# A change to a kernel

A Trainium2 kernel in Tile. Each change is traced through the code before it is run; then its result is given, and at the end why.

## The inputs

From the reference program:

~~~python
D_MODEL = 1024
BATCH = 1
SEQ = 512
DEPTH = 1
MIX_WIDTH = D_MODEL
HEAD_DIM = 64
A_WIDTH = D_MODEL // 4
B_WIDTH = D_MODEL // 2
C_WIDTH = D_MODEL // 4
A_HEADS = A_WIDTH // HEAD_DIM
B_HEADS = B_WIDTH // HEAD_DIM
C_GROUPS = C_WIDTH // HEAD_DIM
IN_COLS = 2 * A_WIDTH + 3 * B_WIDTH + 2 * C_WIDTH
CHUNK = 128
MOBA_BLOCK = 256
MOBA_TOPK = 3
Q_BLK = 64
CONV_WIDTH = 31
MEM_LEN = 256
X_HEADS = 4
X_HEAD_DIM = D_MODEL // X_HEADS
D_FF = 4 * D_MODEL
EPS = 1e-6
kernel_name = "hymba_style_gmlp_moba_conformer_hybrid"
_drawn_inputs = setup_inputs
def setup_inputs(seed: int = 0) -> dict:
    key = jax.random.key(seed)
    ks = jax.random.split(key, 24)
    f32 = jnp.float32
    L = DEPTH
    def nrm(k, shape, scale):
        return jax.random.normal(k, shape, f32) * scale
    def gain(k, shape):
        return 1.0 + 0.05 * jax.random.normal(k, shape, f32)
    return {
        "x": nrm(ks[0], (BATCH, SEQ, D_MODEL), 1.0),
        "mem": nrm(ks[1], (BATCH, MEM_LEN, D_MODEL), 1.0),
        "pre_mix_g": gain(ks[2], (L, D_MODEL)),
        "w_in": nrm(ks[3], (L, D_MODEL, IN_COLS), D_MODEL ** -0.5),
        "gate_ln_g": gain(ks[4], (L, A_WIDTH)),
        "gate_ln_b": nrm(ks[5], (L, A_WIDTH), 0.02),
        "w_s": nrm(ks[6], (L, A_HEADS, CHUNK, CHUNK), CHUNK ** -0.5),
        "b_s": nrm(ks[7], (L, A_HEADS, CHUNK), 0.02),
        "w_dw": nrm(ks[8], (L, CONV_WIDTH, C_WIDTH), CONV_WIDTH ** -0.5),
        "b_dw": nrm(ks[9], (L, C_WIDTH), 0.02),
        "conv_gn_g": gain(ks[10], (L, C_WIDTH)),
        "conv_gn_b": nrm(ks[11], (L, C_WIDTH), 0.02),
        "w_out": nrm(ks[12], (L, MIX_WIDTH, D_MODEL), MIX_WIDTH ** -0.5),
        "post_mix_g": gain(ks[13], (L, D_MODEL)),
        "pre_x_g": gain(ks[14], (L, D_MODEL)),
        "mem_g": gain(ks[15], (L, D_MODEL)),
        "w_xq": nrm(ks[16], (L, D_MODEL, D_MODEL), D_MODEL ** -0.5),
        "w_xkv": nrm(ks[17], (L, D_MODEL, 2 * D_MODEL), D_MODEL ** -0.5),
        "w_xo": nrm(ks[18], (L, D_MODEL, D_MODEL), D_MODEL ** -0.5),
        "post_x_g": gain(ks[19], (L, D_MODEL)),
        "pre_ffn_g": gain(ks[20], (L, D_MODEL)),
        "w_ff1": nrm(ks[21], (L, D_MODEL, D_FF), D_MODEL ** -0.5),
        "w_ff2": nrm(ks[22], (L, D_FF, D_MODEL), D_FF ** -0.5),
        "post_ffn_g": gain(ks[23], (L, D_MODEL)),
    }
def setup_inputs(seed=0):
    import zlib
    import numpy as np
    out = dict(_drawn_inputs(seed))
    spreads = {}
    factors = {'gate_ln_g': 3.277, 'gate_ln_b': 6.839, 'b_s': 5.301, 'b_dw': 2.715, 'conv_gn_b': 5.599}
    for name, (base, spread) in spreads.items():
        noise = np.random.default_rng([zlib.crc32(name.encode()), seed]).standard_normal(out[name].shape)
        drawn = base * np.exp(spread * noise) if base else spread * noise
        out[name] = __import__('jax').numpy.asarray(drawn.astype(out[name].dtype))
    for name, factor in factors.items():
        out[name] = (out[name] * factor).astype(out[name].dtype)
    return out
~~~

## The kernel

This version passes the check below. Parts that the changes do not touch are left out, as marked.

~~~python
import math
from contextlib import ExitStack, nullcontext
import concourse.bass as bass
import concourse.tile as tile
from concourse import mybir
from concourse.masks import make_identity
from concourse._compat import with_exitstack
F32 = mybir.dt.float32
FR = mybir.dt.float32r
AF = mybir.ActivationFunctionType
ALU = mybir.AluOpType
AX = mybir.AxisListType
PSUM = bass.MemoryType.PSUM
P = 128
D = 1024
S = 512
NT = S // P
NK = D // P
M = 256
FF = 4 * D
NF = FF // P
EPS = 1e-6
BH = 8
XH = 4
CONV = 31
MASKED = 1e30
URGENT = 500
WARM = 24
MEM_AT = 1
@with_exitstack
def trunk(ctx: ExitStack, tc: tile.TileContext, a: dict, out: bass.AP):
    nc = tc.nc
    def pool(name, bufs, **kw):
        return ctx.enter_context(tc.tile_pool(name=name, bufs=bufs, **kw))
    const = pool("const", 1)
    gains = pool("gains", 2)
    raws = pool("raws", 3)
    whalf = pool("whalf", 8)
    xts = pool("xts", 4)
    feats = pool("feats", 24)
    kvs = pool("kvs", 16)
    tmps = pool("tmps", 12)
    pts = pool("pts", 2)
    vpool = pool("vpool", 1)
    ypads = pool("ypads", 2)
    psum = pool("psum", 8, space=PSUM)
    uid = [0]
    def nm(s):
        uid[0] += 1
        return f"{s}_{uid[0]}"
    def bank():
        return psum.tile([P, 512], F32, tag="ps", name=nm("ps"))
    def feat(dt=FR):
        return feats.tile([P, 512], dt, tag="feat", name=nm("feat"))
    def kvt(dt=FR):
        return kvs.tile([P, 512], dt, tag="kvt", name=nm("kvt"))
    def tmp(dt=F32):
        return tmps.tile([P, 512], dt, tag="tmp", name=nm("tmp"))
    SLOTS = 64
    fixed = const.tile([P, NT * D + P + 144 + 512 + 8 * SLOTS], F32, name="fixed")
    x_sb = fixed[:, 0:NT * D].rearrange("p (t d) -> p t d", t=NT)
    ident = fixed[:, NT * D:NT * D + P]
    misc = fixed[:, NT * D + P:NT * D + P + 144]
    dist = fixed[:, NT * D + P + 144:NT * D + P + 144 + 512]
    slot = [0]
    def sm(n=1):
        o = NT * D + P + 144 + 512 + 8 * (slot[0] % SLOTS)
        slot[0] += 1
        return fixed[:, o:o + n]
    HALF = [slice(0, 512), slice(512, 1024)]
    def take(gen, amount):
        got = 0.0
        while got < amount:
            step = next(gen, None)
            if not step:
                return
            got += step
    def drain(gen):
        for _ in gen:
            pass
    ENGINES = {mybir.EngineType.PE, mybir.EngineType.Activation, mybir.EngineType.DVE, mybir.EngineType.Pool,
               mybir.EngineType.SP}
    in_order = [True]
    def ahead(n):
        return nullcontext() if in_order[0] else tc.high_priority(n)
    def split(hi, lo, src, scale=None):
        nc.scalar.activation(hi, src, AF.Copy, scale=1.0 if scale is None else scale)
        if scale is None:
            nc.vector.tensor_tensor(out=lo, in0=src, in1=hi.bitcast(F32), op=ALU.subtract)
        else:
            nc.vector.scalar_tensor_tensor(out=lo, in0=src, scalar=scale, in1=hi.bitcast(F32),
                                           op0=ALU.mult, op1=ALU.subtract)
    def mm3(ps, lh, ll, rh, rl, start, stop):
        nc.tensor.matmul(ps, lhsT=lh, rhs=rl, start=start, stop=False)
        nc.tensor.matmul(ps, lhsT=lh, rhs=rh, start=False, stop=False)
        nc.tensor.matmul(ps, lhsT=ll, rhs=rh, start=False, stop=stop)
    def wload(src):
        raw = raws.tile([P, D], F32, tag="raw", name=nm("raw"))
        with ahead(400):
            nc.sync.dma_start(out=raw, in_=src)
        return raw
    class Weights:
        def __init__(self, raw, eng, tag, scales):
            self.parts = []
            for c, g in zip(HALF, scales):
                hi = whalf.tile([P, 512], FR, tag=tag + "hi", name=nm("hi"))
                lo = whalf.tile([P, 512], FR, tag=tag + "lo", name=nm("lo"))
                with ahead(400):
                    if g is None:
                        nc.scalar.activation(hi, raw[:, c], AF.Copy)
                        eng.tensor_tensor(out=lo, in0=raw[:, c], in1=hi.bitcast(F32), op=ALU.subtract)
                    else:
                        split(hi, lo, raw[:, c], scale=g)
                self.parts.append((hi, lo))
        def cols(self, k):
            hi, lo = self.parts[k // 4]
            c = slice(k % 4 * P, k % 4 * P + P)
            return hi[:, c], lo[:, c]
    def wsplit(raw, eng=nc.vector, tag="w", scales=(None, None)):
        return Weights(raw, eng, tag, scales)
    def wblock(src, eng=nc.vector, tag="w", scales=(None, None)):
        return wsplit(wload(src), eng, tag, scales)
    def gblocks(srcs, gT, tag="w"):
        return [wblock(src, tag=tag, scales=(gT[:, 2 * b:2 * b + 1], gT[:, 2 * b + 1:2 * b + 2]))
                for b, src in enumerate(srcs)]
    make_identity(nc, ident)
    wdw = misc[:, 0:2 * CONV].rearrange("p (i j) -> p i j", i=2)
    cpar = misc[:, 64:70].rearrange("p (n i) -> p n i", n=3)
    neghalf = misc[:, 72:80]
    gT = misc[:, 128:144].rearrange("p (n k) -> p n k", n=2)
    gx, gf = gT[:, 0, :], gT[:, 1, :]
    bsT = misc[:, 80:84]
    nc.gpsimd.memset(neghalf, -0.5)
    def gain(src, queue=nc.sync):
        g = gains.tile([P, D], F32, tag="gain", name=nm("gain"))
        queue.dma_start(out=g, in_=bass.AP(tensor=src.tensor, offset=src.offset, ap=[[0, P], [1, D]]))
        return g
    def rstd(parts):
        v = sm()
        if len(parts) == 2:
            nc.vector.tensor_scalar(out=v, in0=parts[0], scalar1=parts[1], scalar2=EPS,
                                    op0=ALU.add, op1=ALU.add)
        else:
            nc.vector.tensor_scalar(out=v, in0=parts[0], scalar1=EPS, scalar2=None, op0=ALU.add)
        r = sm()
        nc.gpsimd.tensor_tensor(out=r, in0=v, in1=neghalf[:, 0:1], op=ALU.pow)
        return r
    def meansq(h):
        junk = tmp()
        s = sm()
        nc.scalar.activation(junk, h, AF.Square, scale=1.0 / math.sqrt(D), accum_out=s)
        return s
    def urgent(fn):
        def wrapped(*args):
            with ahead(1000):
                return fn(*args)
        return wrapped
    @urgent
    def norm_a(src, g):
        r = rstd([meansq(src[:, c]) for c in HALF])
        xs = []
        for c in HALF:
            xn = tmp()
            nc.vector.scalar_tensor_tensor(out=xn, in0=src[:, c], scalar=r, in1=g[:, c], op0=ALU.mult, op1=ALU.mult)
            xs.append(xn)
        return xs
    def norm_b(xs, dst, tt):
        for half in range(2):
            pt = bank()
            for j in range(4):
                nc.tensor.transpose(out=pt[:, j * P:(j + 1) * P], in_=xs[half][:, j * P:(j + 1) * P], identity=ident)
            hi, lo = dst[half]
            c = slice(tt * P, (tt + 1) * P)
            with ahead(1000):
                split(hi[:, :, c], lo[:, :, c], pt.rearrange("p (j c) -> p j c", j=4))
    def new_xt(n, tag="xt"):
        return [(xts.tile([P, 4, n], FR, tag=tag, name=nm("xh")),
                 xts.tile([P, 4, n], FR, tag=tag, name=nm("xl"))) for _ in range(2)]
    def xk(t, k):
        hi, lo = t[k // 4]
        return hi[:, k % 4, :], lo[:, k % 4, :]
    def natural(t, blocks, banks, nt):
        for b, w in enumerate(blocks):
            w = w()
            for j in range(2):
                hi, lo = w.parts[j]
                lh, ll = xk(t, 2 * b + j)
                for tt in range(nt):
                    c = slice(tt * P, (tt + 1) * P)
                    mm3(banks[tt], lh[:, c], ll[:, c], hi, lo,
                        start=(b == 0 and j == 0), stop=(b == len(blocks) - 1 and j == 1))
                    yield 0.64
    def stationary(t, w, ps, tok=slice(0, S), width=S):
        for k in range(NK):
            rh, rl = xk(t, k)
            mm3(ps, *w.cols(k), rh[:, tok], rl[:, tok], start=(k == 0), stop=(k == NK - 1))
            yield 0.64 * width / 512
    def grouped(t, ws, banks, fs=range(4), tok=slice(0, S), width=S):
        for k in range(NK):
            rh, rl = xk(t, k)
            hi, lo = ws[k // 2].parts[k % 2]
            for f, ps in zip(fs, banks):
                c = slice(f * P, (f + 1) * P)
                mm3(ps[:, tok], hi[:, c], lo[:, c], rh[:, tok], rl[:, tok], start=(k == 0), stop=(k == NK - 1))
                yield 0.64 * width / 512
    xt = new_xt(S)
    banks = [bank() for _ in range(NT)]
    wa = []
    wa_raw = []
    def part_a(*pairs):
        for tt, b in pairs:
            c = slice(tt * P, (tt + 1) * P)
            for j in range(2):
                lh, ll = xk(xt, 2 * b + j)
                mm3(banks[tt], lh[:, c], ll[:, c], *wa[b].parts[j],
                    start=(b == 0 and j == 0), stop=(b == 3 and j == 1))
    with tc.manual_schedule(engines=ENGINES):
        g_row = gains.tile([1, D], F32, tag="g_row", name="g_row", bufs=1)
        nc.scalar.dma_start(out=g_row, in_=a["pre_mix_g"].rearrange("(o d) -> o d", o=1))
        for tt in range(NT):
# ... lines 221 to 223 left out
        ones = const.tile([1, P], F32, name="ones")
# ... lines 225 to 230 left out
        for half in range(2):
            nc.tensor.matmul(g_pre[half], lhsT=ones, rhs=g_row[:, HALF[half]], start=True, stop=True)
        def square(tt):
            return [meansq(x_sb[:, tt, c]) for c in HALF]
        def scale(tt, sq):
            r = rstd(sq)
            xs = []
            for c, g in zip(HALF, g_pre):
                xs.append(tmp())
                nc.vector.scalar_tensor_tensor(out=xs[-1], in0=x_sb[:, tt, c], scalar=r, in1=g,
                                               op0=ALU.mult, op1=ALU.mult)
            return xs
# ... lines 243 to 266 left out
    lngb = const.tile([P, 512], F32, name="lngb")
# ... lines 268 to 277 left out
    wsh = const.tile([P, 512], FR, name="wsh")
    wsl = const.tile([P, 512], FR, name="wsl")
# ... lines 280 to 284 left out
    yt = [None] * 8
    split(wsh, wsl, ws_raw)
    us = const.tile([P, NT, 256], F32, name="us")
    vh = tmps.tile([P, NT, 256], FR, tag="vln", name="vh", bufs=2)
    vl = tmps.tile([P, NT, 256], FR, tag="vln", name="vl", bufs=2)
    for tt in range(NT):
# ... lines 291 to 305 left out
    def conv():
        for i in range(2):
# ... lines 308 to 319 left out
            cs = tmps.tile([P, S], F32, tag="cacc", name=nm("cacc"), bufs=2)
# ... lines 321 to 324 left out
        for tt in range(NT):
# ... lines 326 to 342 left out
    def conv_out(i, xc):
        px = bank()
        for tt in range(NT):
            nc.tensor.transpose(out=px[:, tt * P:(tt + 1) * P], in_=xc[:, tt * P:(tt + 1) * P], identity=ident)
        yc = tmp()
        nc.scalar.activation(yc, px, AF.Silu, scale=cpar[:, 1, i:i + 1], bias=cpar[:, 2, i:i + 1])
        hi, lo = feat(), feat()
        split(hi, lo, yc)
        yt[6 + i] = (hi, lo)
    PACE = 1.2
    def with_conv(gen, every):
        due = 0.0
        for step in gen:
            due += step
            while due >= every:
                due -= every
                next(conv_ops, None)
            yield step
    conv_ops = conv()
    for i in range(2):
# ... lines 363 to 367 left out
        y = ypads.tile([P, S], F32, tag="ypad", name=nm("ypad"))
# ... lines 369 to 387 left out
    banks = [bank() for _ in range(NT)]
# ... lines 389 to 391 left out
        pt = bank()
# ... lines 393 to 395 left out
        hi, lo = feat(), feat()
        split(hi, lo, pt)
        yt[i] = (hi, lo)
    drain(vgen)
    vb = vpool.tile([P, NT, 4 * 4 * 64], FR, name="vb")
    for tt in range(NT):
        v4 = vb[:, tt, :].rearrange("p (n s d) -> p n s d", n=4, s=4)
        hi, lo = v4[:, :, 0:4:3, :], v4[:, :, 1:3, :]
        split(hi, lo, banks[tt].rearrange("p (n e d) -> p n e d", n=4, e=2))
    qk = [None] * 4
    ROWS = [slice(0, 64), slice(64, 128)]
    def make_qk(p):
        pq, pk = bank(), bank()
        yield from stationary(xt, wblock(a["w_q"][p], nc.gpsimd), pq)
        qs, ks = [], []
        for e in range(2):
            c = -0.125 * 2.0 ** (2 * p + e + 1)
            q = feat()
            with tc.high_priority(URGENT):
                split(q[ROWS[e]], q[ROWS[1 - e]], pq[ROWS[e]], scale=c)
            qs.append(q)
        yield from stationary(xt, wblock(a["w_k"][p], nc.gpsimd), pk)
        kls = []
        for e in range(2):
            k, kl = feat(), feat()
            nc.gpsimd.memset(kl[ROWS[1 - e]].bitcast(F32), 0.0)
            with tc.high_priority(URGENT):
                split(k[ROWS[e]], kl[ROWS[e]], pk[ROWS[e]])
                nc.scalar.activation(k[ROWS[1 - e]], pk[ROWS[e]], AF.Copy)
            ks.append(k)
            kls.append(kl)
        qk[p] = (qs, ks, kls)
    mT = new_xt(M, "mt")
    kx = []
    vx = {}
    def memory():
        g_mem = gain(a["mem_g"])
        mem_sb = kvs.tile([P, 2, D], F32, tag="mem", name="mem_sb", bufs=1)
        for mt in range(2):
            nc.sync.dma_start(out=mem_sb[:, mt, :], in_=a["mem"][mt * P:(mt + 1) * P, :])
        return [norm_a(mem_sb[:, mt, :], g_mem) for mt in range(2)]
    def memory_t(xs):
        for mt in range(2):
            norm_b(xs[mt], mT, mt)
            yield 0.9
    def make_kx(pairs):
        for f2 in pairs:
            ps = bank()
            for j in range(2):
                yield from stationary(mT, wblock(a["w_xk"][2 * f2 + j], (nc.gpsimd, nc.vector)[j]), ps[:, j * M:(j + 1) * M], slice(0, M), M)
            hi, lo = kvt(), kvt()
            split(hi, lo, ps)
            kx.append((hi, lo))
    def make_vx(half):
        banks = [bank() for _ in range(2)]
        yield from natural(mT, [lambda b=b: wblock(a["w_xv"][half][b], (nc.gpsimd, nc.vector)[b % 2]) for b in range(4)], banks, 2)
        for mt in range(2):
            hi, lo = kvt(), kvt()
            split(hi, lo, banks[mt])
            vx[mt, half] = (hi, lo)
    def project_0(parts, wb, order, tts, banks):
        for k in order:
            while parts[k] is None:
                yield 0
            lh, ll = parts[k]
            for tt in tts:
                c = slice(tt * P, (tt + 1) * P)
                mm3(banks[tt], lh[:, c], ll[:, c], *wb[k // 2].parts[k % 2],
                    start=(k == order[0]), stop=(k == order[-1]))
                yield 0.64
    def project_1(parts, wb, tt, ps):
        c = slice(tt * P, (tt + 1) * P)
        for k in range(NK):
            lh, ll = parts[k]
            mm3(ps, lh[:, c], ll[:, c], *wb[k // 2].parts[k % 2], start=(k == 0), stop=(k == NK - 1))
            yield 0.64
    @urgent
    def scaled(y, g):
        s = meansq(y)
        t = tmp()
        nc.vector.tensor_tensor(out=t, in0=y, in1=g, op=ALU.mult)
        return s, t
    @urgent
    def add_norm(tt, parts):
        r = rstd([s for s, _ in parts])
        for c, (_, t) in zip(HALF, parts):
            nc.vector.scalar_tensor_tensor(out=x_sb[:, tt, c], in0=t, scalar=r, in1=x_sb[:, tt, c],
                                           op0=ALU.mult, op1=ALU.add)
    @urgent
    def unit_rows(src):
        r = rstd([meansq(src[:, c]) for c in HALF])
        xs = []
        for c in HALF:
            xs.append(tmp())
            nc.vector.tensor_scalar(out=xs[-1], in0=src[:, c], scalar1=r, scalar2=None, op0=ALU.mult)
        return xs
    def project(parts, w, order, g_post, nxt, after, g_next):
        wb = {}
        for k in order:
            if k // 2 not in wb:
                wb[k // 2] = wblock(w[0][k // 2])
        first = []
        for tts in ((0, 1), (2, 3)):
            banks = {tt: bank() for tt in tts}
            yield from project_0(parts, wb, order, tts, banks)
            first += [scaled(banks[tt], g_post[:, HALF[0]]) for tt in tts]
        wb = [wblock(w[1][b]) for b in range(4)]
        xs = []
        for tt in range(NT):
            ps = bank()
            gen = project_1(parts, wb, tt, ps)
            if tt >= 2:
                take(gen, 3.5)
                norm_b(xs[tt - 2], nxt, tt - 2)
            yield from gen
            add_norm(tt, [first[tt], scaled(ps, g_post[:, HALF[1]])])
            xs.append(unit_rows(x_sb[:, tt, :]))
        ws = gblocks(after, g_next, "after")
        outs = [bank() for _ in range(4)]
        gen = grouped(nxt, ws, outs, tok=slice(0, 256), width=256)
        take(gen, 4.5)
        norm_b(xs[2], nxt, 2)
        take(gen, 4.5)
        norm_b(xs[3], nxt, 3)
        drain(gen)
        drain(grouped(nxt, ws, outs, tok=slice(256, 512), width=256))
        nxt_out.append(outs)
    nxt_out = []
    xt2 = new_xt(S)
    g1 = gain(a["post_mix_g"])
    def scores(h):
        p, e = divmod(h, 2)
        qs, ks, kls = qk[p]
        ssum = sm(NT)
        pos = []
        ps_x = bank()
        ps_y = bank()
        ps_z = bank()
        sb_x, sb_y, sb_z = tmp(), tmp(), tmp()
        place = [(ps_y, sb_y, 384), (ps_z, sb_z, 0), (ps_y, sb_y, 0), (ps_x, sb_x, 0)]
        for qt in (3, 2, 0, 1):
            w = (qt + 1) * P
            ps, sb, o = place[qt]
            c = slice(qt * P, (qt + 1) * P)
            nc.tensor.matmul(ps[:, o:o + w], lhsT=qs[e][:, c], rhs=ks[e][:, 0:w], start=True, stop=False)
            nc.tensor.matmul(ps[:, o:o + w], lhsT=qs[e][:, c], rhs=kls[e][:, 0:w], start=False, stop=True)
        with tc.high_priority(URGENT):
            softmax(h, place, ssum)
        return [(sb, o) for _, sb, o in place]
    def softmax(h, place, ssum):
        for qt in (3, 2, 0, 1):
# ... lines 547 to 550 left out
            nc.vector.tensor_tensor_reduce(out=t, in0=dist[:, 512 - w:512], in1=ps[:, o:o + w],
                                           scale=2.0 ** -(h + 1), scalar=3e38, op0=ALU.add, op1=ALU.min,
                                           accum_out=nmax)
            nc.scalar.activation(t, t, AF.Exp, scale=-1.0, bias=nmax, accum_out=ssum[:, qt:qt + 1])
        rs = sm(NT)
        nc.vector.reciprocal(out=rs, in_=ssum)
        for qt in (3, 2, 0, 1):
            w = (qt + 1) * P
            ps, sb, o = place[qt]
            t = sb[:, o:o + w]
            nc.scalar.activation(t, t, AF.Copy, scale=rs[:, qt:qt + 1])
    def probs_t(place):
        ph = pts.tile([P, NT, 512], FR, tag="pT", name=nm("ph"))
        pl = pts.tile([P, NT, 512], FR, tag="pT", name=nm("pl"))
        for qt in (3, 2, 0, 1):
            w = (qt + 1) * P
            sb, o = place[qt]
            pt = bank()
            for kt in range(qt + 1):
                nc.tensor.transpose(out=pt[:, kt * P:(kt + 1) * P], in_=sb[:, o + kt * P:o + (kt + 1) * P],
                                    identity=ident)
            c = slice(qt * P, (qt + 1) * P)
            with tc.high_priority(URGENT):
                split(ph[:, 0:qt + 1, c], pl[:, 0:qt + 1, c], pt[:, 0:w].rearrange("p (k c) -> p k c", c=P))
        return ph, pl
    def attend(h, ph, pl, y):
        po = bank()
        for kt in range(NT):
            for n, pp in enumerate((ph, pl)):
                nc.tensor.matmul(po[:, kt * P:], lhsT=vb[:, kt, h * P:(h + 1) * P], rhs=pp[:, kt, kt * P:],
                                 start=(kt == 0 and n == 0), stop=(kt == NT - 1 and n == 1))
        r, o = ROWS[h % 2], ROWS[1 - h % 2]
        t = tmp()
        with tc.high_priority(URGENT):
            nc.scalar.activation(t[r], po[o], AF.Copy)
            nc.vector.tensor_tensor(out=y[r], in0=po[r], in1=t[r], op=ALU.add)
    mem_x = memory()
    done_qk = [0]
    def filler_work():
        for p in range(1, 4):
            yield from make_qk(p)
            done_qk[0] = p
            if p == MEM_AT:
                yield from memory_t(mem_x)
        yield from make_kx(range(4))
        for half in range(2):
            yield from make_vx(half)
        yield from project(yt, a["w_out"], (0, 1, 6, 7, 2, 3, 4, 5), g1, xt2, [a["w_xq"][0][b] for b in range(4)], gx)
    drain(with_conv(make_qk(0), PACE))
    filler = with_conv(filler_work(), PACE)
    LAG = 4.9
    take(filler, 3)
    place = scores(0)
    take(filler, 2 * LAG)
    yb = None
    conv_x = [None, None]
    conv_age = [0, 0]
    def conv_check():
        for i in range(2):
            if cacc[i] is not None:
                conv_age[i] += 1
                if conv_age[i] == 3:
                    conv_x[i] = conv_norm(i)
                elif conv_age[i] == 6:
                    conv_out(i, conv_x[i])
    for h in range(BH):
        nxt = None
        if h + 1 < BH:
            while done_qk[0] < (h + 1) // 2:
                take(filler, 0.1)
            nxt = scores(h + 1)
        pp = probs_t(place)
        take(filler, LAG)
        conv_check()
        if h % 2 == 0:
            yb = tmp()
        attend(h, *pp, yb)
        if h % 2 == 1:
            hi, lo = feat(), feat()
            split(hi, lo, yb)
            yt[2 + h // 2] = (hi, lo)
        take(filler, LAG)
        conv_check()
        place = nxt
    drain(conv_ops)
    for i in range(2):
        if conv_x[i] is None:
            conv_x[i] = conv_norm(i)
    for i in range(2):
        if yt[6 + i] is None:
            conv_out(i, conv_x[i])
    drain(filler)
    early = nxt_out.pop()
    ot = [None] * 8
    xq = [None] * 8
    def xq_out(n, ps):
        hi, lo = feat(), feat()
        split(hi, lo, ps, scale=1.0 / 16)
        xq[n] = (hi, lo)
    def make_xq(h):
        fs = (0, 1) if h == 2 else (2, 3)
        banks = [bank() for _ in fs]
        yield from grouped(xt2, xq_w, banks, fs)
        for f, ps in zip(fs, banks):
            xq_out(4 + f, ps)
    def x_scores(h):
        kh, kl = kx[h]
        sbs = []
        for tp in range(2):
            ps = bank()
            for u in range(2):
                c = slice((2 * tp + u) * P, (2 * tp + u + 1) * P)
                for i in range(2):
                    m = slice(i * M, (i + 1) * M)
                    qh, ql = xq[2 * h + i]
                    mm3(ps[:, u * M:(u + 1) * M], qh[:, c], ql[:, c], kh[:, m], kl[:, m],
                        start=(i == 0), stop=(i == 1))
            nmax = sm(2)
            nc.vector.tensor_reduce(out=nmax, in_=ps.rearrange("p (u m) -> p u m", u=2), op=ALU.max, axis=AX.X,
                                    negate=True)
            sb = tmp()
            ssum = sm(2)
            for u in range(2):
                m = slice(u * M, (u + 1) * M)
                nc.scalar.activation(sb[:, m], ps[:, m], AF.Exp, bias=nmax[:, u:u + 1], accum_out=ssum[:, u:u + 1])
            rs = sm(2)
            nc.vector.reciprocal(out=rs, in_=ssum)
            for u in range(2):
                m = slice(u * M, (u + 1) * M)
                nc.vector.tensor_scalar(out=sb[:, m], in0=sb[:, m], scalar1=rs[:, u:u + 1], scalar2=None,
                                        op0=ALU.mult)
            sbs.append(sb)
        return sbs
    def x_probs_t(sbs):
        ph = pts.tile([P, 2, S], FR, tag="pT", name=nm("ph"))
        pl = pts.tile([P, 2, S], FR, tag="pT", name=nm("pl"))
        for tp in range(2):
            pt = bank()
            for mt in range(2):
                for u in range(2):
                    nc.tensor.transpose(out=pt[:, mt * M + u * P:mt * M + (u + 1) * P],
                                        in_=sbs[tp][:, u * M + mt * P:u * M + (mt + 1) * P], identity=ident)
            c = slice(tp * M, (tp + 1) * M)
            split(ph[:, :, c], pl[:, :, c], pt.rearrange("p (m c) -> p m c", m=2))
        return ph, pl
    def x_attend(h, ph, pl):
        for i in range(2):
            po = bank()
            for mt in range(2):
                vh_, vl_ = vx[mt, h // 2]
                c = slice((h % 2) * 256 + i * P, (h % 2) * 256 + (i + 1) * P)
                mm3(po, vh_[:, c], vl_[:, c], ph[:, mt, :], pl[:, mt, :], start=(mt == 0), stop=(mt == 1))
            hi, lo = feat(), feat()
            split(hi, lo, po)
            ot[2 * h + i] = (hi, lo)
    for n in range(4):
        xq_out(n, early[n])
    xt3 = new_xt(S)
    g3 = gain(a["post_x_g"])
    xq_w = gblocks([a["w_xq"][1][b] for b in range(4)], gx)
    def filler2():
        for h in (2, 3):
            yield from make_xq(h)
            done_qk[0] = h
        yield from project(ot, a["w_xo"], tuple(range(8)), g3, xt3, [a["w_ff1"][0][b] for b in range(4)], gf)
    done_qk[0] = 1
    filler = filler2()
    take(filler, 2.5)
    place = x_scores(0)
    take(filler, 4)
    for h in range(XH):
        nxt = None
        if h + 1 < XH:
            while done_qk[0] < h + 1:
                take(filler, 0.1)
            nxt = x_scores(h + 1)
        pp = x_probs_t(place)
        take(filler, 2.5)
        x_attend(h, *pp)
        take(filler, 2.5)
        place = nxt
    drain(filler)
    early = nxt_out.pop()
    g5 = gain(a["post_ffn_g"])
    fs = []
    for n in range(NF // 4):
        banks = early
        if n > 0:
            banks = [bank() for _ in range(4)]
            drain(grouped(xt3, gblocks([a["w_ff1"][n][b] for b in range(4)], gf), banks))
        for ps in banks:
            t = kvt(F32) if n < 4 else feat(F32)
            nc.scalar.activation(t, ps, AF.Relu)
            nc.gpsimd.tensor_tensor(out=t, in0=t, in1=t, op=ALU.mult)
            fs.append(t)
    banks = [(bank(), bank()) for _ in range(NT)]
    def ff2(f, fh, fl, w, tts, halves=(0, 1)):
        for tt in tts:
            c = slice(tt * P, (tt + 1) * P)
            for half in halves:
                mm3(banks[tt][half], fh[:, c], fl[:, c], *w.parts[half],
                    start=(f == 0), stop=(f == NF - 1))
    TAIL = 4
    tail = []
    for f in range(NF):
        w = wblock(a["w_ff2"][f])
        fh = pts.tile([P, S], FR, tag="fh", name=nm("fh"), bufs=TAIL)
        fl = pts.tile([P, S], FR, tag="fl", name=nm("fl"), bufs=TAIL)
        split(fh, fl, fs[f])
        if f < NF - TAIL:
            ff2(f, fh, fl, w, range(NT))
        else:
            tail.append((f, fh, fl, w))
    for tt in range(NT):
        parts = []
        for half in range(2):
            for t in tail:
                ff2(*t, [tt], [half])
            parts.append(scaled(banks[tt][half], g5[:, HALF[half]]))
        add_norm(tt, parts)
        for c in HALF:
            nc.sync.dma_start(out=out[tt * P:(tt + 1) * P, c], in_=x_sb[:, tt, c])
def _layout(i):
    import numpy as np
    def f(n):
        return np.asarray(i[n])[0]
    def stat(w):
        n = w.shape[1] // P
        return w.reshape(NK, P, n, P).transpose(2, 1, 0, 3).reshape(n, P, D)
    def nat(w):
        return w.reshape(4, 2, P, 512).transpose(0, 2, 1, 3).reshape(4, P, D)
    def halves(w):
        return np.stack([nat(w[:, 0:512]), nat(w[:, 512:1024])])
    w_in, w_xkv = f("w_in"), f("w_xkv")
    arrays = {
        "x": np.asarray(i["x"])[0],
        "mem": np.asarray(i["mem"])[0],
        "w_a": nat(w_in[:, 0:512]),
        "w_q": stat(w_in[:, 512:1024]),
        "w_k": stat(w_in[:, 1024:1536]),
        "w_v": nat(w_in[:, 1536:2048]),
        "w_c": stat(w_in[:, 2048:2560]),
        "w_sT": f("w_s").transpose(0, 2, 1),
        "b_sT": f("b_s").T,
        "w_dwT": f("w_dw").T.reshape(2, P, CONV).transpose(1, 0, 2),
        "c_par": np.stack([f("b_dw"), f("conv_gn_g"), f("conv_gn_b")]).reshape(3, 2, P).transpose(2, 0, 1),
        "w_out": halves(f("w_out")),
        "w_xq": halves(f("w_xq")),
        "w_xk": stat(w_xkv[:, 0:D]),
        "w_xv": halves(w_xkv[:, D:2 * D]),
        "w_xo": halves(f("w_xo")),
        "w_ff1": np.stack([nat(f("w_ff1")[:, c:c + 512]) for c in range(0, FF, 512)]),
        "gains_T": np.stack([f("pre_x_g"), f("pre_ffn_g")]).reshape(2, NK, P).transpose(2, 0, 1),
        "w_ff2": f("w_ff2").reshape(NF, P, D),
    }
    for n in ("pre_mix_g", "gate_ln_g", "gate_ln_b", "post_mix_g", "mem_g", "post_x_g", "post_ffn_g"):
        arrays[n] = f(n)
    return {n: np.ascontiguousarray(v) for n, v in arrays.items()}
def kernel(**inputs):
    import concourse.bacc as bacc
    from concourse.bass_utils import run_bass_kernel_spmd
    arrays = _layout(inputs)
    nc = bacc.Bacc("TRN2", target_bir_lowering=False, num_devices=1, dynamic_dma_scratch_size=1024)
    aps = {n: nc.dram_tensor(f"in_{n}", v.shape, mybir.dt.from_np(v.dtype), kind="ExternalInput").ap()
           for n, v in arrays.items()}
    out = nc.dram_tensor("out", (S, D), F32, kind="ExternalOutput").ap()
    with tile.TileContext(nc, auto_bufs=True) as tc:
        trunk(tc, aps, out)
    r = run_bass_kernel_spmd(nc, [{f"in_{n}": v for n, v in arrays.items()}], core_ids=[0])
    return r.results[0]["out"].reshape(1, S, D)
~~~

## The check

Each version is built for the chip and then run in the instruction-level simulator with its race detector on. The run must end, and the outputs must be finite and agree with the reference within bounds. A version can fail by a data race, a semaphore race, a deadlock, NaN or inf, wrong values, a read of memory that it has not written, or a refusal by the build. The simulator fills memory that was never written with NaN and refuses most reads of bytes that still belong to an earlier tile. Tile gives a tile its slot at its first write; tiles of one tag take their slots in the order in which the code first writes them, while other ready work may be reordered; a deadlock over slots is found when the kernel is built.

## Change 1, to the kernel above

~~~diff
--- before.py
+++ after.py
@@ -90,8 +90,9 @@
         else:
             nc.vector.scalar_tensor_tensor(out=lo, in0=src, scalar=scale, in1=hi.bitcast(F32),
                                            op0=ALU.mult, op1=ALU.subtract)
+    latest = [None]
     def mm3(ps, lh, ll, rh, rl, start, stop):
-        nc.tensor.matmul(ps, lhsT=lh, rhs=rl, start=start, stop=False)
+        latest[0] = nc.tensor.matmul(ps, lhsT=lh, rhs=rl, start=start, stop=False)
         nc.tensor.matmul(ps, lhsT=lh, rhs=rh, start=False, stop=False)
         nc.tensor.matmul(ps, lhsT=ll, rhs=rh, start=False, stop=stop)
     def wload(src):
@@ -489,7 +490,7 @@
             xs.append(tmp())
             nc.vector.tensor_scalar(out=xs[-1], in0=src[:, c], scalar1=r, scalar2=None, op0=ALU.mult)
         return xs
-    def project(parts, w, order, g_post, nxt, after, g_next):
+    def project(parts, w, order, g_post, put, after):
         wb = {}
         for k in order:
             if k // 2 not in wb:
@@ -506,20 +507,24 @@
             gen = project_1(parts, wb, tt, ps)
             if tt >= 2:
                 take(gen, 3.5)
-                norm_b(xs[tt - 2], nxt, tt - 2)
+                put(xs[tt - 2], tt - 2)
             yield from gen
             add_norm(tt, [first[tt], scaled(ps, g_post[:, HALF[1]])])
             xs.append(unit_rows(x_sb[:, tt, :]))
-        ws = gblocks(after, g_next, "after")
-        outs = [bank() for _ in range(4)]
-        gen = grouped(nxt, ws, outs, tok=slice(0, 256), width=256)
-        take(gen, 4.5)
-        norm_b(xs[2], nxt, 2)
-        take(gen, 4.5)
-        norm_b(xs[3], nxt, 3)
-        drain(gen)
-        drain(grouped(nxt, ws, outs, tok=slice(256, 512), width=256))
-        nxt_out.append(outs)
+        after(xs)
+    def plain_after(nxt, blocks, g_next):
+        def after(xs):
+            ws = gblocks(blocks, g_next, "after")
+            outs = [bank() for _ in range(4)]
+            gen = grouped(nxt, ws, outs, tok=slice(0, 256), width=256)
+            take(gen, 4.5)
+            norm_b(xs[2], nxt, 2)
+            take(gen, 4.5)
+            norm_b(xs[3], nxt, 3)
+            drain(gen)
+            drain(grouped(nxt, ws, outs, tok=slice(256, 512), width=256))
+            nxt_out.append(outs)
+        return after
     nxt_out = []
     xt2 = new_xt(S)
     g1 = gain(a["post_mix_g"])
@@ -595,7 +600,8 @@
         yield from make_kx(range(4))
         for half in range(2):
             yield from make_vx(half)
-        yield from project(yt, a["w_out"], (0, 1, 6, 7, 2, 3, 4, 5), g1, xt2, [a["w_xq"][0][b] for b in range(4)], gx)
+        yield from project(yt, a["w_out"], (0, 1, 6, 7, 2, 3, 4, 5), g1, lambda xs, tt: norm_b(xs, xt2, tt),
+                           plain_after(xt2, [a["w_xq"][0][b] for b in range(4)], gx))
     drain(with_conv(make_qk(0), PACE))
     filler = with_conv(filler_work(), PACE)
     LAG = 4.9
@@ -705,14 +711,255 @@
             ot[2 * h + i] = (hi, lo)
     for n in range(4):
         xq_out(n, early[n])
-    xt3 = new_xt(S)
     g3 = gain(a["post_x_g"])
     xq_w = gblocks([a["w_xq"][1][b] for b in range(4)], gx)
+    NM = NF // 8
+    GROUPS = NF // 4
+    AHEAD = 2
+    g5 = gain(a["post_ffn_g"])
+    fq = [feats.tile([P, 4, S], F32, tag="fq", name=nm("fq"), bufs=8) for _ in range(GROUPS)]
+    def small(shape, dt=FR):
+        return pts.tile(shape, dt, tag="small", name=nm("small"), bufs=14)
+    def sub(out, in0, in1):
+        nc.gpsimd.tensor_tensor(out=out, in0=in0, in1=in1, op=ALU.subtract)
+    class Block:
+        def __init__(self, shape, sources, not_before=None):
+            self.shape = shape
+            self.raw = {}
+            for at, src in sources:
+                self.raw[at] = raws.tile(shape, F32, tag="quarter", name=nm("quarter"), bufs=RAWS)
+                with ahead(400):
+                    for dst, part in src(self.raw[at]):
+                        d = nc.sync.dma_start(out=dst, in_=part)
+                        if not_before is not None:
+                            tc.add_manual_dep(d.ins, not_before.ins.name, mybir.DependencyInfo(
+                                mybir.DependencyClass.NoSync, mybir.DependencyReason.DATA), reason="room")
+            self.done = set()
+        def of(self, p):
+            r = self.raw
+            if p not in (1, 2) and "t1" not in self.done:
+                sub(r[0, 0], r[0, 1], r[0, 0])
+                self.done.add("t1")
+            if p in (6, 7, 4) and "t2" not in self.done:
+                sub(r[0, 1], r[1, 1], r[0, 1])
+                sub(r[1, 1], r[1, 1], r[0, 0])
+                self.done.add("t2")
+            if p == 4:
+                sub(r[1, 0], r[1, 1], r[1, 0])
+            src = r[{1: (0, 0), 2: (1, 0), 5: (0, 0), 3: (1, 1), 6: (1, 1), 7: (0, 1), 4: (1, 0)}[p]]
+            hi = whalf.tile(self.shape, FR, tag="fhi", name=nm("fhi"), bufs=HALVES)
+            lo = whalf.tile(self.shape, FR, tag="flo", name=nm("flo"), bufs=HALVES)
+            split(hi, lo, src)
+            return hi, lo
+    RAWS = 10
+    HALVES = 3
+    RAWS = 9
+    xo = {}
+    xf = {}
+    def put_ff(xs, tt):
+        i = tt // 2
+        c = slice(tt % 2 * P, tt % 2 * P + P)
+        if tt % 2 == 0:
+            for j in range(2):
+                xf[i, j] = tmps.tile([P, 4, 256], F32, tag="xf", name=nm("xf"), bufs=8)
+            for p in ((1, 2), (6, 5, 7, 3, 4))[i]:
+                xo[p] = (small([P, 4, 256]), small([P, 4, 256]))
+            if i == 1:
+                for n in range(1, 5):
+                    xf[f"s{n}"] = tmps.tile([P, 4, 256], F32, tag="xf", name=nm("xf"), bufs=8)
+        for j in range(2):
+            pt = bank()
+            for k in range(4):
+                nc.tensor.transpose(out=pt[:, k * P:(k + 1) * P], in_=xs[j][:, k * P:(k + 1) * P], identity=ident)
+            with ahead(1000):
+                nc.vector.tensor_tensor(out=xf[i, j][:, :, c], in0=pt.rearrange("p (k c) -> p k c", k=4),
+                                        in1=gf[:, 4 * j:4 * j + 4].unsqueeze(2).to_broadcast([P, 4, P]), op=ALU.mult)
+        def part(p, src):
+            hi, lo = xo[p]
+            with ahead(1000):
+                split(hi[:, :, c], lo[:, :, c], src[:, :, c])
+        def s(n, in0, in1, op, eng):
+            with ahead(1000):
+                eng.tensor_tensor(out=xf[f"s{n}"][:, :, c], in0=in0[:, :, c], in1=in1[:, :, c], op=op)
+        if i == 0:
+            part(1, xf[0, 0])
+            part(2, xf[0, 1])
+        else:
+            s(1, xf[1, 0], xf[1, 1], ALU.add, nc.vector)
+            s(2, xf["s1"], xf[0, 0], ALU.subtract, nc.vector)
+            part(6, xf["s2"])
+            part(5, xf["s1"])
+            s(3, xf[0, 0], xf[1, 0], ALU.subtract, nc.gpsimd)
+            s(4, xf[0, 1], xf["s2"], ALU.subtract, nc.gpsimd)
+            part(3, xf["s4"])
+            part(7, xf["s3"])
+            part(4, xf[1, 1])
+    def group(n):
+        def src(i, j):
+            def parts(t):
+                v = t.rearrange("p (b k) c -> p b k c", b=2)
+                for b in range(2):
+                    w = a["w_ff1"][n][2 * i + b].rearrange("p (k c) -> p k c", k=2)
+                    yield v[:, b], w[:, :, j * 256:(j + 1) * 256]
+            return parts
+        return Block([P, 4, 256], [((i, j), src(i, j)) for i, j in ((0, 0), (1, 0), (0, 1), (1, 1))],
+                     ff_after if n < 3 else None)
+    def products1(xs):
+        first = [(0, 1), (0, 2), (1, 1), (1, 2)]
+        rest = (5, 3, 6, 7, 4)
+        work = first + [(n, p) for n in range(2) for p in rest]
+        work += [(n, p) for n in range(2, GROUPS) for p in (1, 2) + rest]
+        blocks = {}
+        ready = {}
+        banks = {}
+        kept = {}
+        def prepare(at):
+            if at < len(work):
+                n, p = work[at]
+                for m in (n, n + 1):
+                    if m < GROUPS and m not in blocks:
+                        blocks[m] = group(m)
+                ready[at] = blocks[n].of(p)
+        def out(n, p, ps):
+            def quarter(i, j):
+                return fq[n][:, 2 * j:2 * j + 2, i * 256:(i + 1) * 256]
+            def done(i, j, in0, in1, op):
+                q = quarter(i, j)
+                nc.vector.tensor_tensor(out=q, in0=in0, in1=in1, op=op)
+                nc.gpsimd.scalar_tensor_tensor(out=q, in0=q, scalar=0.0, in1=q, op0=ALU.max, op1=ALU.mult)
+            def copy(name):
+                kept[n, name] = tmp()
+                nc.scalar.activation(kept[n, name], ps, AF.Copy)
+            two = lambda t: t.rearrange("p (f c) -> p f c", f=2)
+            with ahead(300):
+                if p == 1:
+                    copy("p1")
+                elif p == 2:
+                    done(0, 0, two(ps), two(kept.pop((n, "p1"))), ALU.add)
+                elif p == 5:
+                    banks[n, "p5"] = ps
+                elif p == 3:
+                    banks[n, "p3"] = ps
+                elif p == 6:
+                    copy("u2")
+                    u4 = tmp()
+                    nc.vector.tensor_tensor(out=u4, in0=banks[n, "p5"], in1=kept.pop((n, "u2")), op=ALU.add)
+                    done(0, 1, two(banks.pop((n, "p3"))), two(u4), ALU.add)
+                elif p == 7:
+                    copy("u3")
+                    done(1, 1, two(banks.pop((n, "p5"))), two(kept[n, "u3"]), ALU.add)
+                else:
+                    done(1, 0, two(kept.pop((n, "u3"))), two(ps), ALU.subtract)
+        for at in range(AHEAD):
+            prepare(at)
+        for at, (n, p) in enumerate(work):
+            if at in (2, 4):
+                put_ff(xs[at // 2 + 1], at // 2 + 1)
+            prepare(at + AHEAD)
+            wh, wl = ready.pop(at)
+            xh, xl = xo[p]
+            if p in (6, 7):
+                ps = banks[n, "chain"]
+            else:
+                ps = bank()
+            if p == 1:
+                banks[n, "chain"] = ps
+            for f in range(2):
+                c = slice(f * P, (f + 1) * P)
+                for k in range(4):
+                    o = ps[:, f * 256:(f + 1) * 256]
+                    begin = f == 0 and k == 0 and p not in (6, 7)
+                    for w, x, first_, last_ in ((wh, xl, begin, False), (wh, xh, False, False),
+                                                (wl, xh, False, f == 1 and k == 3)):
+                        nc.tensor.matmul(o, lhsT=w[:, k, c], rhs=x[:, k, :], start=first_, stop=last_,
+                                         skip_group_check=True)
+            out(n, p, ps)
+    def chunk(m):
+        def src(q, i, j):
+            def parts(t):
+                f = 8 * m + 4 * i + 2 * q
+                yield t, a["w_ff2"][f:f + 2].rearrange("f p c -> p f c")[:, :, j * 512:(j + 1) * 512]
+            return parts
+        return [Block([P, 2, 512], [((i, j), src(q, i, j)) for i, j in ((1, 0), (0, 0), (0, 1), (1, 1))])
+                for q in range(2)]
+    def products2():
+        kept = {p: (bank(), bank()) for p in (2, 3, 4)}
+        p_sum = {p: small([P, 2, 512], F32) for p in (1, 5, 6, 7)}
+        work = [(m, p) for m in range(NM) for p in ((2, 1, 3, 5, 4, 6, 7) if m < NM - 1 else (1, 5, 6, 7, 2, 3, 4))]
+        blocks = {0: chunk(0)}
+        sums = {}
+        ready = {}
+        rows = [[None, None] for _ in range(NT)]
+        def tokens(m, p):
+            x = lambda i, j: fq[2 * m + j][:, :, i * 256:(i + 1) * 256]
+            def s(n, in0, in1, op):
+                if (m, n) not in sums:
+                    sums[m, n] = small([P, 4, 256], F32)
+                    nc.gpsimd.tensor_tensor(out=sums[m, n], in0=in0(), in1=in1(), op=op)
+                return sums[m, n]
+            s1 = lambda: s(1, lambda: x(1, 0), lambda: x(1, 1), ALU.add)
+            s2 = lambda: s(2, s1, lambda: x(0, 0), ALU.subtract)
+            s3 = lambda: s(3, lambda: x(0, 0), lambda: x(1, 0), ALU.subtract)
+            s4 = lambda: s(4, lambda: x(0, 1), s2, ALU.subtract)
+            src = {1: lambda: x(0, 0), 2: lambda: x(0, 1), 3: s4, 4: lambda: x(1, 1), 5: s1, 6: s2, 7: s3}[p]()
+            hi, lo = small([P, 4, 256]), small([P, 4, 256])
+            split(hi, lo, src)
+            return hi, lo
+        def prepare(at):
+            if at < len(work):
+                m, p = work[at]
+                if at % 7 == 3 and m + 1 < NM:
+                    blocks[m + 1] = chunk(m + 1)
+                th, tl = tokens(m, p)
+                ready[at] = (th, tl, [blocks[m][q].of(p) for q in range(2)])
+        def finish(tt, half, y):
+            rows[tt][half] = scaled(y, g5[:, HALF[half]])
+            if None not in rows[tt]:
+                add_norm(tt, rows[tt])
+                for c in HALF:
+                    nc.sync.dma_start(out=out[tt * P:(tt + 1) * P, c], in_=x_sb[:, tt, c])
+        prepare(0)
+        for at, (m, p) in enumerate(work):
+            prepare(at + 1)
+            th, tl, ws = ready.pop(at)
+            keeps = p in kept
+            ps = kept[p] if keeps else (bank(), bank())
+            order = [(q, tt) for q in range(2) for tt in range(2)]
+            if at == len(work) - 1:
+                order = [(q, tt) for tt in range(2) for q in range(2)]
+            for q, tt in order:
+                c = slice(tt * P, (tt + 1) * P)
+                for kk in range(2):
+                    k = 2 * q + kk
+                    mm3(ps[tt], th[:, k, c], tl[:, k, c], ws[q][0][:, kk, :], ws[q][1][:, kk, :],
+                        start=(k == 0 and (m == 0 or not keeps)), stop=(k == 3 and (m == NM - 1 or not keeps)))
+            if not keeps:
+                for tt in range(2):
+                    with ahead(1000):
+                        if m == 0:
+                            nc.scalar.activation(p_sum[p][:, tt, :], ps[tt], AF.Copy)
+                        else:
+                            nc.vector.tensor_tensor(out=p_sum[p][:, tt, :], in0=ps[tt], in1=p_sum[p][:, tt, :],
+                                                    op=ALU.add)
+            if m == NM - 1 and p == 7:
+                for o, in0, in1 in ((6, 1, 6), (7, 6, 7), (6, 6, 5), (5, 7, 5)):
+                    nc.vector.tensor_tensor(out=p_sum[o], in0=p_sum[in0], in1=p_sum[in1], op=ALU.add)
+                for tt in range(2):
+                    finish(2 + tt, 1, p_sum[5][:, tt, :])
+            if m == NM - 1 and keeps:
+                u, op, i, j = {2: (1, ALU.add, 0, 0), 3: (6, ALU.add, 0, 1), 4: (7, ALU.subtract, 1, 0)}[p]
+                for tt in range(2):
+                    y = p_sum[u][:, tt, :]
+                    with ahead(1000):
+                        nc.vector.tensor_tensor(out=y, in0=y, in1=ps[tt], op=op)
+                    finish(2 * i + tt, j, y)
+            yield 1
+    ff_after = latest[0]
     def filler2():
         for h in (2, 3):
             yield from make_xq(h)
             done_qk[0] = h
-        yield from project(ot, a["w_xo"], tuple(range(8)), g3, xt3, [a["w_ff1"][0][b] for b in range(4)], gf)
+        yield from project(ot, a["w_xo"], tuple(range(8)), g3, put_ff, products1)
     done_qk[0] = 1
     filler = filler2()
     take(filler, 2.5)
@@ -730,46 +977,7 @@
         take(filler, 2.5)
         place = nxt
     drain(filler)
-    early = nxt_out.pop()
-    g5 = gain(a["post_ffn_g"])
-    fs = []
-    for n in range(NF // 4):
-        banks = early
-        if n > 0:
-            banks = [bank() for _ in range(4)]
-            drain(grouped(xt3, gblocks([a["w_ff1"][n][b] for b in range(4)], gf), banks))
-        for ps in banks:
-            t = kvt(F32) if n < 4 else feat(F32)
-            nc.scalar.activation(t, ps, AF.Relu)
-            nc.gpsimd.tensor_tensor(out=t, in0=t, in1=t, op=ALU.mult)
-            fs.append(t)
-    banks = [(bank(), bank()) for _ in range(NT)]
-    def ff2(f, fh, fl, w, tts, halves=(0, 1)):
-        for tt in tts:
-            c = slice(tt * P, (tt + 1) * P)
-            for half in halves:
-                mm3(banks[tt][half], fh[:, c], fl[:, c], *w.parts[half],
-                    start=(f == 0), stop=(f == NF - 1))
-    TAIL = 4
-    tail = []
-    for f in range(NF):
-        w = wblock(a["w_ff2"][f])
-        fh = pts.tile([P, S], FR, tag="fh", name=nm("fh"), bufs=TAIL)
-        fl = pts.tile([P, S], FR, tag="fl", name=nm("fl"), bufs=TAIL)
-        split(fh, fl, fs[f])
-        if f < NF - TAIL:
-            ff2(f, fh, fl, w, range(NT))
-        else:
-            tail.append((f, fh, fl, w))
-    for tt in range(NT):
-        parts = []
-        for half in range(2):
-            for t in tail:
-                ff2(*t, [tt], [half])
-            parts.append(scaled(banks[tt][half], g5[:, HALF[half]]))
-        add_norm(tt, parts)
-        for c in HALF:
-            nc.sync.dma_start(out=out[tt * P:(tt + 1) * P, c], in_=x_sb[:, tt, c])
+    drain(products2())
 def _layout(i):
     import numpy as np
     def f(n):
~~~

### Trace

1. Hunks in order.
 - `mm3` stores its first matmul in `latest[0]`.
 - `project` now takes `put` and `after`; the old ending moves into `plain_after`. The `w_out` call passes `norm_b` into `xt2`.
 - `xt3` goes. New tiles: `fq` (8 of [P,4,512]), `small` (14 of 4 KiB), `quarter` (9 of 4 KiB), `fhi`/`flo` (3 each) and `xf` (8).
 - New code: `Block`, `put_ff`, `group`, `products1`, `chunk`, `products2`, all over the `ps` banks.
 - `filler2` passes `put_ff` and `products1`. The old feed-forward tail becomes `drain(products2())`.

2. Does the first projection still behave? The bodies match line for line: `norm_b(xs, xt2, tt)`, then `gblocks`, four banks, the two half-width `grouped` runs, and `nxt_out.append(outs)`. `early = nxt_out.pop()` still follows `drain(filler)`. `ff_after = latest[0]` is set before `filler2` is advanced, so `group` finds a matmul there.

3. Is the seven-product scheme right? With A(i,k) the token halves and B(k,j) the weight quarters, `put_ff` makes s1=A10+A11, s2=s1−A00, s3=A00−A10, s4=A01−s2. The required weights are T1=B01−B00, T2=B11−T1, T3=B11−B01 and T4=T2−B10. The products are P1=A00·B00, P2=A01·B10, P3=s4·B11, P4=A11·T4, P5=s1·T1, P6=s2·T2 and P7=s3·T3. The outputs are C00=P1+P2, C01=P1+P6+P5+P3, C10=P1+P6+P7−P4 and C11=P1+P6+P7+P5.

4. `Block.of` works in place. `sub(r[0, 0], r[0, 1], r[0, 0])` turns slot 00 into T1. For p in (6, 7, 4), once, `sub(r[0, 1], r[1, 1], r[0, 1])` makes slot 01 T3, and `sub(r[1, 1], r[1, 1], r[0, 0])` makes slot 11 T2. For p=4, slot 10 becomes T2−B10=T4. So the order of products matters: 1 before T1, 2 before 4, and 3 before any of 6, 7, 4, since product 3 reads slot (1, 1) as B11.

5. `products1` order: the first entries are (0,1),(0,2),(1,1),(1,2), then 5,3,6,7,4 for each n; later groups run 1,2,5,3,6,7,4. `prepare` is called in that order with a lead of two. Product 1 reads B00, 2 reads B10, 5 reads T1, 3 reads B11, and then 6 triggers T2. Every group is right, the first, a middle one and n=7.

6. Is `xo[p]` full before it is read? At work 0 to 3 only p=1 and 2 run; their token columns were put at projection trips tt=2 and 3. `put_ff(xs[2], 2)` comes at work 2 and `put_ff(xs[3], 3)` at work 4, both ahead of the matmuls of work 4, which is (0, 5). Each call fills 128 columns of the 256, so both halves exist.

7. The chained bank: p=1 starts with `start` only at f=0, k=0. The Trainium skill's PSUM page says such a matmul clears the bits of the whole 2 KiB bank on its quadrants, and that a later matmul without the flag overwrites where the bit is clear. So f=1 at columns 256 to 511 overwrites. Products 6 and 7 then add, giving P1+P6 and P1+P6+P7. `copy("p1")`, `copy("u2")` and `copy("u3")` read the bank before the next product writes it, and Tile orders those accesses. C00, C01, C11 and C10 follow step 3. The final `max(q,0)*q` is relu squared, on GpSimd with SBUF operands.

8. Could the slots lock? `xo` takes 14 `small` tiles. In `products2`, `p_sum` persists in four, leaving ten for sums and hi/lo pairs: s1, s2, s4 plus about three pairs at once makes nine. A chunk uses eight of nine `quarter` slots; the next chunk's loads wait for splits that need no later quarter. PSUM: `kept` holds six banks, and one unkept product takes the other two. No cycle is seen. A space total is not formed here: `auto_bufs=True` chooses every address itself.

9. `chunk` indices: `f = 8*m + 4*i + 2*q`, and k=2q+kk, so row tile 8m+4i+k meets `fq[2*m+j]` slot k, which holds column tile 8m+4j+k. They agree.

10. `products2` order for m=0, 1, 2 is (2,1,3,5,4,6,7). For m=1: 2 reads B10; 1 reads B00; 3 makes T1 and reads slot 11 as B11; 5 reads T1; 4 makes T3, T2, T4; 6 reads T2; 7 reads T3. Correct.

11. For m=NM−1=3 the order is (1,5,6,7,2,3,4). Product 1 reads B00 and 5 reads T1. Product 6 runs the t2 pair, so slot 11 becomes B11−T1. Product 7 reads T3 and 2 reads B10, untouched. Product 3 then runs `src = r[... 3: (1, 1) ...]`. Does anything restore B11? `raw` is loaded only in `__init__`, and `done` only prevents repeats. Product 3 therefore multiplies s4 by T2. Product 4 still gets T2−B10, which is right.

12. Does a later line cancel that? At p=7 the sums form p_sum[6]=P1+P6, p_sum[7]=that+P7, p_sum[6] += P5, p_sum[5]=P1+P6+P7+P5. At p=3 the entry is `3: (6, ALU.add, 0, 1)`, so C01 becomes P1+P6+P5 plus `kept[3]`. The last chunk's share of `kept[3]` is s4·B11 − s4·T1. The term −s4·T1, over 512 inner rows, stays in tokens 0 to 255, columns 512 to 1023.

13. How large is it? s4 combines four hidden quarters and T1 is a difference of two weight quarters, so each inner term carries roughly 1.25·4·2=10 units of variance against about 1.5 for a true term. 512·10=5120 compares with 4096·1.5=6144: an error near the size of the value. `scaled` also folds it into the row's mean square, so the left columns of those rows shift too. Everything stays finite.

14. The remaining access, `finish`: all eight halves of `rows` are set before each `add_norm`, and each operand is written first.

15. Forecast: wrong values, certain on every schedule, because the clobber is in program order and Tile keeps that order on `r[1, 1]`. A refusal or slot cycle could come earlier, but no printed line shows one.

Verdict before the run: it gives wrong values (chance of passing: 3 in 100).

### Result

The version was refused by the build.

~~~text
ValueError: I-4036: Engine Pool is invalid for TensorScalarPtr instruction. Must be DVE. A scalar_tensor_tensor runs only on the Vector engine (DVE), and the compiler refuses the program. Use nc.vector.scalar_tensor_tensor
  line 514, in project: after(xs)
  line 876, in products1: out(n, p, ps)
  line 838, in out: done(0, 0, two(ps), two(kept.pop((n, "p1"))), ALU.add)
  line 829, in done: nc.gpsimd.scalar_tensor_tensor(out=q, in0=q, scalar=0.0, in1=q, op0=ALU.max, op1=ALU.mult)
~~~

## Trying a fix

The build refuses the Pool engine for a `scalar_tensor_tensor`, which runs only on the Vector engine. Line 829, `nc.gpsimd.scalar_tensor_tensor` in `done`, was added by the change; lines 838, 876 and 514 are its callers, reached at the first product 2. It is the only printed call of that operation on `nc.gpsimd`. The repair must compute max(q,0)*q on a legal engine; `nc.vector` does so in place on the same SBUF tile. The refusal hid the wrong values that steps 11 and 12 found: `products2` in its last chunk asks for product 3 after 6, when slot (1, 1) holds T2. Deferring product 3 is deliberate, since its finish needs `p_sum[6]`, formed at product 7. So product 4 goes first, while T2 exists, and T2+T1 then restores B11.

~~~diff
--- before.py
+++ after.py
@@ -745,4 +745,6 @@
                 sub(r[1, 1], r[1, 1], r[0, 0])
                 self.done.add("t2")
+            if p == 3 and "t2" in self.done:
+                nc.gpsimd.tensor_tensor(out=r[1, 1], in0=r[1, 1], in1=r[0, 0], op=ALU.add)
             if p == 4:
                 sub(r[1, 0], r[1, 1], r[1, 0])
@@ -827,5 +829,5 @@
                 q = quarter(i, j)
                 nc.vector.tensor_tensor(out=q, in0=in0, in1=in1, op=op)
-                nc.gpsimd.scalar_tensor_tensor(out=q, in0=q, scalar=0.0, in1=q, op0=ALU.max, op1=ALU.mult)
+                nc.vector.scalar_tensor_tensor(out=q, in0=q, scalar=0.0, in1=q, op0=ALU.max, op1=ALU.mult)
             def copy(name):
                 kept[n, name] = tmp()
@@ -886,5 +888,5 @@
         kept = {p: (bank(), bank()) for p in (2, 3, 4)}
         p_sum = {p: small([P, 2, 512], F32) for p in (1, 5, 6, 7)}
-        work = [(m, p) for m in range(NM) for p in ((2, 1, 3, 5, 4, 6, 7) if m < NM - 1 else (1, 5, 6, 7, 2, 3, 4))]
+        work = [(m, p) for m in range(NM) for p in ((2, 1, 3, 5, 4, 6, 7) if m < NM - 1 else (1, 5, 6, 7, 2, 4, 3))]
         blocks = {0: chunk(0)}
         sums = {}
~~~

The Vector call has the legal engine and the same operands. In the last chunk product 4 reads T2-B10, then product 3 reads T2+T1=B11 up to fp32 rounding; every other chunk runs 3 before T2 exists and skips the addition. No tile or bank is added, and s2 lives one product longer within 14 `small` slots. The refusal came early, so a space or slot fault in `products2`, or a group check on the shared banks, may still show. Chance of passing: 77 in 100.

The patched version was refused by the build.

~~~text
PeakLoopError: pack FATAL on SB (fail_noalt): failing tile kvt_kvs_74 (2048B), peak=216128, live_at_fail=216128, shortfall=2048B — no free window for the failing tile and no placed tile left to move out of its way: the committed schedule keeps more bytes live together than the packer could lay out
  line 1027, in kernel: with tile.TileContext(nc, auto_bufs=True) as tc:
~~~

### A second try, on top of the first

The engine fault is gone; a space fault that it hid now shows. The packer finds no window for `kvt_kvs_74` of 2048 bytes, shortfall 2048 at 216128 live; line 1027 only closes the context. `kvt` tiles hold `kx` and `vx`, read until the last `x_attend`. The change gives the feed-forward loads their own tag `quarter`, nine slots of 4 KiB, with those of groups 0, 1 and 2 also held back by `ff_after`. That matmul precedes every `x_scores` and `x_attend`, so 36 KiB of loads, and 24 KiB of `fhi`/`flo` splits that need nothing else, are likely scheduled beside live `kvt` tiles. The repair must move the gate: at `products1`, `latest[0]` is in the last projection group, after every reader of `kvt`. `RAWS` of 8 frees 4 KiB more and still holds two groups or one chunk.

~~~diff
--- before.py
+++ after.py
@@ -756,5 +756,5 @@
     RAWS = 10
     HALVES = 3
-    RAWS = 9
+    RAWS = 8
     xo = {}
     xf = {}
@@ -806,5 +806,5 @@
             return parts
         return Block([P, 4, 256], [((i, j), src(i, j)) for i, j in ((0, 0), (1, 0), (0, 1), (1, 1))],
-                     ff_after if n < 3 else None)
+                     latest[0] if n < 3 else None)
     def products1(xs):
         first = [(0, 1), (0, 2), (1, 1), (1, 2)]
@@ -957,5 +957,4 @@
                     finish(2 * i + tt, j, y)
             yield 1
-    ff_after = latest[0]
     def filler2():
         for h in (2, 3):
~~~

`products1` calls `nc.tensor.matmul` directly, so groups 0, 1 and 2 share the gate, and their loads cannot meet `kx` or `vx`. The gate matmul needs none of them, and later blocks wait on slots that earlier products free, so no cycle appears. The risk is the next peak: `fixed` 21, `fq` 64, `small` 56, `quarter` 32 and `fhi`/`flo` 24 KiB make 197 before gains and `tmp` tiles, which is tight. The exact packer limit is not printed. Chance of passing: 62 in 100.

The patched version passed the check.

The patched version passed the simulator's check; it was not run on a chip. It cures the engine refusal, the order of product 3 and the space fault. The later gate and `RAWS = 8` were run together, so neither is proven to be needed alone, and the early loads being the tiles in the way stays an inference. Given up are one `quarter` slot and the overlap of the loads of groups 0, 1 and 2 with cross attention.

## Why change 1 failed

Two rules are at work: the first stopped this version, and the second stopped it once the engine was mended. The first comes from the message: a `scalar_tensor_tensor` runs only on the Vector engine. The builder tests engine and instruction at the call, so it makes no difference that `q` is a slice of the SBUF tile `fq[n]`. The old feed-forward code kept clear of it by squaring with a Scalar relu and a Pool `tensor_tensor`.

The second is a rule of space: the tiles that the committed schedule keeps live together must fit in SBUF. Before the change the feed-forward weights were loaded through the tag `raw`. Tiles of one tag are first written in code order, so those loads waited their turn behind the projection weights. The tag `quarter` has no such queue in front of it; for the first groups only the gate and the tag's own free slots limit how early their loads may be scheduled. The last run bears out that a later gate, together with one slot fewer, makes the layout fit.

On a chip. The build refuses this version, so no program exists and nothing reaches a chip.

The trace in hindsight. Step 7 went wrong. It wrote "The final `max(q,0)*q` is relu squared, on GpSimd with SBUF operands", checking arithmetic and memory but assuming that Pool has the instruction. In the printed kernel `scalar_tensor_tensor` is called only on `nc.vector`, as in `split`, `norm_a`, `scale` and `add_norm`, while `nc.gpsimd` gets `tensor_tensor` and `memset`. That contrast marked the new call as an unproven pairing. Step 15's claim that no printed line shows a refusal is therefore false, and its forecast of wrong values as certain did not come true, since the build stops first. Step 14 is false as worded too: `if None not in rows[tt]` calls `add_norm` once the two halves of that one row are set, not all eight.

Step 8 counted slots and set the space total aside. It did not ask which new loads could be scheduled early, beside tiles of cross attention, and space was the second refusal.

Steps 11 and 12 found a further fault that the code supports: product 3 of the last chunk reads T2 where it needs B11. No run shows it alone. Step 13's estimate was not run either.

To carry over. When a change issues a fused operation such as `scalar_tensor_tensor` on an engine that the kernel never used for it, check that the engine accepts that instruction, as well as the memory of its operands. When it gives loads a tag of their own, check what still keeps them from being scheduled beside older live tiles.
